# A change to a kernel

A Trainium2 kernel in Tile. Each change is traced through the code before it is run; then its result is given, and at the end why.

## The inputs

From the reference program:

~~~python
D_MODEL = 1024
BATCH = 1
SEQ = 512
DEPTH = 2
NUM_META = 16
MIX_WIDTH = D_MODEL
ATTN_HEADS = D_MODEL // 256
QK_NOPE_DIM = 128
QK_ROPE_DIM = 64
V_HEAD_DIM = 128
Q_LORA_RANK = 3 * D_MODEL // 8
KV_LORA_RANK = D_MODEL // 4
ATTN_WIDTH = ATTN_HEADS * V_HEAD_DIM
ATTN_SCALE = 1.0 / math.sqrt(QK_NOPE_DIM + QK_ROPE_DIM)
ROPE_THETA = 10000.0
Q_BLOCK = 128
SSM_WIDTH = MIX_WIDTH - ATTN_WIDTH
SSM_GROUP = 16
SSM_GROUPS = SSM_WIDTH // SSM_GROUP
SSM_STATE = 64
SSM_CHUNK = 128
DT_MIN = 0.001
DT_MAX = 0.1
IN_WIDTH = Q_LORA_RANK + KV_LORA_RANK + QK_ROPE_DIM + SSM_WIDTH
FFN_HIDDEN = -(-8 * D_MODEL // (3 * 256)) * 256
RMS_EPS = 1e-6
kernel_name = "hymba_mla_s5_hybrid_block"
~~~

The reference program's inputs, by name, type and shape:

~~~text
x: float32 [1, 512, 1024]
meta_tokens: float32 [16, 1024]
norm_mix_g: float32 [2, 1024]
w_in: float32 [2, 1024, 1216]
q_norm_g: float32 [2, 384]
w_uq: float32 [2, 384, 768]
kv_norm_g: float32 [2, 256]
w_ukv: float32 [2, 256, 1024]
ssm_a_re: float32 [2, 32, 64]
ssm_a_im: float32 [2, 32, 64]
ssm_log_dt: float32 [2, 32]
ssm_b_re: float32 [2, 32, 64, 16]
ssm_b_im: float32 [2, 32, 64, 16]
ssm_c_re: float32 [2, 32, 16, 64]
ssm_c_im: float32 [2, 32, 16, 64]
ssm_d: float32 [2, 512]
w_glu: float32 [2, 512, 512]
attn_out_g: float32 [2, 512]
ssm_out_g: float32 [2, 512]
w_o: float32 [2, 1024, 1024]
norm_ffn_g: float32 [2, 1024]
w_gate: float32 [2, 1024, 2816]
w_up: float32 [2, 1024, 2816]
w_down: float32 [2, 2816, 1024]
final_norm_g: float32 [1024]
~~~

## The kernel

This version passes the check below. Parts that the changes do not touch are left out, as marked.

~~~python
import math
from contextlib import ExitStack
import numpy as np
import concourse.bass as bass
import concourse.tile as tile
from concourse import mybir
from concourse._compat import with_exitstack
F32 = mybir.dt.float32
F32R = mybir.dt.float32r
BF16 = mybir.dt.bfloat16
I32 = mybir.dt.int32
AF = mybir.ActivationFunctionType
# ... lines 13 to 15 left out
SEQ = 512
DEPTH = 2
NM = 16
L = SEQ + NM
HALF = L // 2
NH = 4
# ... lines 22 to 37 stand in the diff
for _n, _k in (("mix", 8), ("q", 3), ("kv", 2), ("attn", 4), ("ssm", 4), ("ffn", 8), ("d", 4)):
    GAIN[_n] = (_c, _k)
    _c += _k
GAINS_L = _c
GAINS = GAINS_L * DEPTH + 8
@with_exitstack
def trunk(ctx: ExitStack, tc: tile.TileContext, A, out, dbg=None):
    nc = tc.nc
# ... lines 46 to 63 stand in the diff
        return ps.tile([128, 2, 512], F32, tag="acc", name=name)
    def halves(ap):
        return ap.rearrange("p (a b) -> p a b", a=2)
    def pv(p):
        return p[:, :, 0:HALF]
    def dump(name, ap):
        if name in dbg:
            nc.sync.dma_start(dbg[name], ap)
    def tt(e, o, a, b, op):
        e.tensor_tensor(out=o, in0=a, in1=b, op=op)
    def mul(e, o, a, b):
        tt(e, o, a, b, ALU.mult)
    h = []
    for k in range(8):
        t = cp.tile([128, L], F32, name=f"h{k}")
        nc.sync.dma_start(t, A["hT"][:, k, :])
        h.append(t)
    cst = cp.tile([128, 386], F32, name="cst")
    nc.scalar.dma_start(cst, A["cst"])
    gains = cp.tile([128, GAINS], F32, name="gains")
    nc.scalar.dma_start(gains, A["gains"])
    ident, ones = cst[:, 0:128], cst[:, 128:256]
    sneg, spos = cst[:, 384:385], cst[:, 385:386]
    rope = cp.tile([128, 2 * L], F32, name="rope")
# ... lines 88 to 93 left out
    def gain(l, n, k):
        c, _ = GAIN[n]
        c += l * GAINS_L + k
        return gains[:, c:c + 1]
    def wload(src, lo_on=V):
        n = src.shape[-1]
        raw = wp.tile([128, WC], F32, tag="raw", name="raw", bufs=3)
        nc.sync.dma_start(raw[:, :n], src)
        hi = wp.tile([128, WC], F32R, tag="whi", name="whi")
        lo = wp.tile([128, WC], F32R, tag="wlo", name="wlo")
        S.copy(hi[:, :n], raw[:, :n])
        tt(lo_on, lo[:, :n], raw[:, :n], hi[:, :n].bitcast(F32), ALU.subtract)
        return hi, lo
# ... lines 107 to 115 left out
    def linear(xs, src, evac, lo_on=V, ms=None):
        K = len(xs)
        per = src.shape[-1] // (K * 128)
        late = None
        for c in range(src.shape[0]) if ms is None else ms:
            w = wload(src[c], lo_on)
            for i in range(per):
                acc = acc2()
                product(acc, w, i * K * 128, xs)
                if late is not None:
                    evac(*late)
                late = c * per + i, acc
                yield
        evac(*late)
        yield
    def run(g):
        for _ in g:
            pass
    def split(dst, src, scale=None):
        hi, lo = dst
        if scale is None:
            S.copy(hi, src)
            tt(V, lo, src, hi.bitcast(F32), ALU.subtract)
        else:
# ... lines 140 to 154 stand in the diff
        V.tensor_scalar(out=y.bitcast(I32), in0=t.bitcast(I32), scalar1=-1, scalar2=0x5F3759DF, op0=ALU.mult, op1=ALU.add)
        for _ in range(3):
            mul(V, t, y, y)
# ... lines 158 to 165 stand in the diff
        S.activation(halves(row), acc[0:1, :, 0:HALF], AF.Copy, scale=1.0 / n, bias=eps)
        w = np_.tile([NC, 3 * CT], F32, tag="nw", name="nw", bufs=2)
        m, y, t = (w[:, i * CT:(i + 1) * CT] for i in range(3))
        nc.sync.dma_start(m, row)
        rsqrt(y, t, m)
# ... lines 171 to 177 stand in the diff
            nc.sync.dma_start(cols[:, 1:5], d[:, 16:L].rearrange("a (i p) -> p (a i)", p=128))
        return r
# ... lines 180 to 189 stand in the diff
        def rnd(o, x, c):
            E.tensor_scalar(out=o, in0=x, scalar1=c, scalar2=MAGIC, op0=ALU.mult, op1=ALU.add)
            E.tensor_scalar(out=o, in0=o, scalar1=-MAGIC, scalar2=None, op0=ALU.add)
        def stt(o, a, s, b, op0, op1):
            E.scalar_tensor_tensor(out=o, in0=a, scalar=s, in1=b, op0=op0, op1=op1)
        def exp(o, x):
            n, r, s = small("n"), small("r"), small("s")
            xc = small("xc")
            E.tensor_scalar(out=xc, in0=x, scalar1=-87.0, scalar2=88.0, op0=ALU.max, op1=ALU.min)
            rnd(n, xc, 1.4426950408889634)
            stt(r, n, -0.693359375, xc, ALU.mult, ALU.add)
            stt(r, n, 2.12194440e-4, r, ALU.mult, ALU.add)
# ... lines 202 to 208 stand in the diff
            stt(o, s, 1.0, e.bitcast(F32), ALU.add, ALU.mult)
        dt, mag, x, th = small("dt"), small("mag"), small("x"), small("th")
        exp(dt, ldt)
        yield
        mul(E, x, lr, dt)
        exp(mag, x)
        yield
        mul(E, th, li, dt)
        k, r, z, s, c = (small(n) for n in ("k", "r", "z", "s", "c"))
        rnd(k, th, 2.0 / math.pi)
# ... lines 219 to 230 left out
        yield
        m, am, b = small("m"), small("am"), small("b")
        rnd(m, k, 0.25)
        stt(m, m, -4.0, k, ALU.mult, ALU.add)
        stt(am, m, -1.0, m, ALU.mult, ALU.max)
        E.tensor_scalar(out=b, in0=am, scalar1=-1.0, scalar2=2.0, op0=ALU.mult, op1=ALU.add)
        mul(E, b, b, m)
        E.tensor_scalar(out=am, in0=am, scalar1=-1.0, scalar2=1.0, op0=ALU.mult, op1=ALU.add)
        cs, sn, t = small("cs"), small("sn"), small("t")
        mul(E, cs, am, c)
        mul(E, t, b, s)
        tt(E, cs, cs, t, ALU.subtract)
        mul(E, sn, am, s)
# ... lines 244 to 256 stand in the diff
            t1 = tq[:, 0:n]
            dr, di, ar, ai = re[:, d:d + n], im[:, d:d + n], re[:, a0:a0 + n], im[:, a0:a0 + n]
            mul(E, dr, ar, br)
            mul(E, t1, ai, bi)
            tt(E, dr, dr, t1, ALU.subtract)
            mul(E, di, ar, bi)
            mul(E, t1, ai, br)
            tt(E, di, di, t1, ALU.add)
        cmul(pr, pi, 2, 1, 1, pr[:, 1], pi[:, 1])
        cmul(pr, pi, 3, 2, 1, pr[:, 2], pi[:, 2])
        cmul(pr, pi, 5, 4, 1, pr[:, 4], pi[:, 4])
        yield
        nr, den, u = small("nr"), small("den"), small("u")
        CR, CI = small("CR"), small("CI")
        ni = pi[:, 1]
        E.tensor_scalar(out=nr, in0=pr[:, 1], scalar1=-1.0, scalar2=None, op0=ALU.add)
        mul(E, den, lr, lr)
        mul(E, u, li, li)
        tt(E, den, den, u, ALU.add)
        V.reciprocal(out=den, in_=den)
        mul(E, CR, nr, lr)
        mul(E, u, ni, li)
        tt(E, CR, CR, u, ALU.add)
        mul(E, CR, CR, den)
        mul(E, CI, ni, lr)
# ... lines 282 to 293 stand in the diff
            S.activation(pir[:, j], pi[:, 7 - j], AF.Copy, scale=sneg)
        S.activation(pr, pr, AF.Copy, scale=spos)
        S.activation(pi, pi, AF.Copy, scale=-1.0)
        yield
        mag8 = cp.tile([128, NL], F32, tag="mag8", name="mag8", bufs=DEPTH)
        mul(E, mag8, mag, mag)
        mul(E, mag8, mag8, mag8)
        mul(E, mag8, mag8, mag8)
        def square(dr, di, ar, ai):
            q = small("q")
            mul(E, q, ai, ai)
            mul(E, dr, ar, ar)
            tt(E, dr, dr, q, ALU.subtract)
            stt(di, ar, 2.0, ai, ALU.mult, ALU.mult)
        def power2(a, n):
            for i in range(n):
                b2 = small("e0"), small("e1")
# ... lines 311 to 318 stand in the diff
        E.tensor_scalar(out=a[1], in0=a[1], scalar1=sneg, scalar2=None, op0=ALU.mult)
        for x, n in ((lo, 3), (hi, 4)):
            E.memset(x[0][:, 0], 1.0)
# ... lines 322 to 330 left out
            yield
        prm["mag8", l] = mag8
        prm.update(prr=prr, pir=pir, CR=CRk, CIn=CIn, CIp=CIp, prs=pr, pim=pi, lo=lo, hi=hi)
    def prep_tables(l, q, ea, eb):
        gs = slice(q * 8, q * 8 + 8)
        def big(ap, ax, n):
            return ap[:, :, gs].rearrange("p t g -> p g t").unsqueeze(ax).to_broadcast([128, 8, 9, 8])
        hi = [big(x, 3, 9) for x in prm["hi"]]
        lo = [big(x, 2, 8) for x in prm["lo"]]
# ... lines 340 to 346 stand in the diff
            nc.sync.dma_start(dst[:, x * 8 * TW:(x + 1) * 8 * TW], t)
            yield
        mats["tab", l, q] = dst
# ... lines 350 to 356 stand in the diff
            return ap[:, gs].unsqueeze(2).to_broadcast([128, 4, HC])
        bb1, bb2, t = (raw[:, i * 64:(i + 1) * 64].rearrange("p (g h) -> p g h", g=4) for i in (4, 5, 6))
        for o, x, y, ci in ((bb1, b1, b2, "CIn"), (bb2, b2, b1, "CIp")):
            mul(ea, o, x, bh(prm["CR"]))
            mul(ea, t, y, bh(prm[ci]))
            tt(ea, o, o, t, ALU.add)
        yield
        def power(E, dst, tmp, x1, x2, p1, p2, n):
            def bt(ap):
                return ap.unsqueeze(2).to_broadcast([128, 4, n, HC])
            def bp(ap):
                return ap[:, :, gs].rearrange("p t g -> p g t").unsqueeze(3).to_broadcast([128, 4, n, HC])
            mul(E, dst, bt(x1), bp(p1))
# ... lines 370 to 387 stand in the diff
        mats["c8", l, u] = dst
# ... lines 389 to 395 stand in the diff
        mats["k", l, u] = dst
        yield
    def prep(l, ea, eb):
        yield from prep_small(l)
        for q in range(4):
            yield from prep_quarter(l, q, ea, eb)
    def prep_quarter(l, q, ea, eb):
        yield from prep_tables(l, q, ea, eb)
        for u in range(2):
            yield from prep_mats(l, q * 2 + u, ea, eb)
# ... lines 406 to 412 stand in the diff
                split((x[:, 0], x[:, 1]), h[k], gain(self.l, self.n, k))
                self.xs.append(x)
            self.sq.add(h[k])
        def R(self):
# ... lines 417 to 511 stand in the diff
                S.copy(sw[b * 32:(b + 1) * 32], src[(b ^ 1) * 32:((b ^ 1) + 1) * 32])
            mul(V, src, src, rcos)
            mul(V, sw, sw, rsin)
            tt(V, src, src, sw, ALU.add)
            split((dst[:, 0], dst[:, 1]), src)
        ud = [dp.tile([CT, 128, NC], F32, name=f"ud{l}_{q}") for q in range(4)]
# ... lines 518 to 529 stand in the diff
            tt(V, halves(t), pv(acc), halves(R()), ALU.mult)
            if m == 6:
                rope_to(kr, t)
                return
            if m < 6:
                i, xs2, sq, g = m - 4, ckv, sqkv, "kv"
            else:
# ... lines 537 to 588 stand in the diff
            Pw, off = wide("P"), 0
            for i in range(5):
                n, w = (16 if i == 0 else 128), ends[i]
                acc = acc2("sc")
                spans = [(0, 0, max(256, w))] if i < 4 else [(0, 0, HALF), (1, HALF, HALF)]
                qs = slice(tt0[i], tt0[i] + 128)
                for a, s0, sn in spans:
                    o, ks = acc[:, a, 0:sn], slice(s0, s0 + sn)
                    for j, (qi, ki) in enumerate(((0, 0), (0, 1), (1, 0))):
                        T.matmul(o, qn[hd][:, qi, qs], kn[hd][:, ki, ks], start=j == 0, stop=False)
                        T.matmul(o, qr[hd // 2][rows, qi, qs], kr[rows, ki, ks], start=False,
                                 stop=j == 2 and i == 4 and a == 0)
                dg = acc[:, 0, 0:16] if i == 0 else acc[:, 0, w - 128:w] if i < 4 else acc[:, 1, 136:264]
                mw = 16 if i == 0 else 128
                T.matmul(dg, identb, maskb[:, 0:mw], start=False, stop=True)
                sv = acc[0:n, 0, 0:w] if i < 4 else acc[0:n, :, 0:HALF]
                Pi = Pw[:, off:off + w]
                off += w
                po = Pi[0:n, 0:w] if i < 4 else halves(Pi)[0:n]
                st3 = np_.tile([128, 4], F32, tag="st", name="st")
                V.tensor_reduce(out=st3[0:n, 0:1], in_=sv, axis=AX.X if i < 4 else AX.XY, op=ALU.max)
                V.tensor_scalar(out=st3[0:n, 1:2], in0=st3[0:n, 0:1], scalar1=-SCALE, scalar2=None, op0=ALU.mult)
                S.activation(po, sv, AF.Exp, bias=st3[0:n, 1:2], scale=SCALE, accum_out=st3[0:n, 2:3])
                V.reciprocal(out=st3[0:n, 3:4], in_=st3[0:n, 2:3])
                V.tensor_scalar(out=Pi[0:n, 0:w], in0=Pi[0:n, 0:w], scalar1=st3[0:n, 3:4], scalar2=None, op0=ALU.mult)
                Ps.append(Pi)
                yield
        def values(hd, Ps):
            tiles = [pair("PT") for _ in range(4)]
            PT = [tiles[0], tiles[1], tiles[2], tiles[3], tiles[3]]
# ... lines 619 to 621 left out
            for j in range(5):
                sn, s0 = (16 if j == 0 else 128), tt0[j]
                pt = acc2("ptr")
                for i in range(j, 5):
                    n = 16 if i == 0 else 128
                    o = pt[0:sn, 1, 256:272] if i == 0 else pt[0:sn, (i - 1) // 2, ((i - 1) % 2) * 128:((i - 1) % 2) * 128 + 128]
                    T.transpose(o, Ps[i][0:n, s0:s0 + sn], ident[0:n, 0:n])
                x = PT[j]
                def part(c0, c1, src):
                    n = src.shape[0]
                    v = (lambda ap: ap) if len(src.shape) == 2 else halves
                    split((v(x[0:n, 0, c0:c1]), v(x[0:n, 1, c0:c1])), src)
                if j < 2:
                    part(0, 512, pt[0:sn, :, 0:256])
                    if j == 0:
                        part(512, 528, pt[0:sn, 1, 256:272])
# ... lines 638 to 644 left out
                yield
            acc = acc2("pvo")
            for a in range(2):
                js = range(3) if a == 0 else range(5)
                for j in js:
                    sn = 16 if j == 0 else 128
# ... lines 651 to 688 stand in the diff
            if not Ra:
                Ra.append(rnorm(sqa.acc, 512))
            t = single("wo")
            tt(V, halves(t), pv(acc), halves(Ra[0]), ALU.mult)
            tt(P, h[m], h[m], t, ALU.add)
        Rs = []
        def ev_ssm(m, acc):
            if not Rs:
                Rs.append(rnorm(sqs.acc, 512, 16 * EPS))
            t = single("wo")
            tt(V, halves(t), pv(acc), halves(Rs[0]), ALU.mult)
            hv = h[m].rearrange("p (c j) -> p j c", j=CT)
# ... lines 701 to 709 stand in the diff
        R2 = []
        def ev_up(i, ga, ua, hid):
            if not R2:
                R2.append(single("R2"))
                S.activation(R2[0], nf.R(), AF.Copy, scale=0.5)
            gt = wide("g")
            g, th = gt[:, 0:L], gt[:, L:2 * L]
            tt(V, halves(g), pv(ga), halves(nf.R()), ALU.mult)
            S.activation(th, g, AF.Tanh, scale=0.5)
            V.scalar_tensor_tensor(out=g, in0=th, scalar=1.0, in1=g, op0=ALU.add, op1=ALU.mult)
            tt(V, halves(th), pv(ua), halves(R2[0]), ALU.mult)
            mul(V, g, g, th)
# ... lines 722 to 727 stand in the diff
            last = t0 + ph == NHT
            for i in range(t0, t0 + ph):
# ... lines 730 to 735 stand in the diff
                ev_up(i, ga, ua, hid)
                step(nxt, 2)
            for m in range(8):
                w = wload(A["w_down"][l, m][:, t0 * 128:(t0 + ph) * 128])
                acc = acc2("da")
                product(acc, w, 0, hid)
                tt(V, halves(h[m]), pv(acc), halves(h[m]), ALU.add)
                if last:
# ... lines 744 to 749 stand in the diff
    for k in range(8):
        norms_in[0].add(k)
    for l in range(DEPTH):
        layer(l, norms_in[l], norms_in[l + 1], prep(l + 1, P, P) if l + 1 < DEPTH else iter(()))
    sq = norms_in[DEPTH].sq
    acc = acc2("nacc")
    for a in range(2):
        T.matmul(acc[:, a, 0:HALF], ones, sq.acc[:, a * HALF:(a + 1) * HALF], start=True, stop=True)
    m, y, t = single("fm"), single("fy"), single("ft")
    V.tensor_scalar(out=halves(m), in0=pv(acc), scalar1=1.0 / D, scalar2=EPS, op0=ALU.mult, op1=ALU.add)
    rsqrt(y, t, m)
    for k in range(8):
        o = single("o")
        V.scalar_tensor_tensor(out=o, in0=h[k], scalar=gains[:, GAINS_L * DEPTH + k:GAINS_L * DEPTH + k + 1], in1=y,
                               op0=ALU.mult, op1=ALU.mult)
        nc.sync.dma_start(out[:, k, :], o[:, NM:])
def _tiles(w, per):
    l, k, m = w.shape
    k, m = k // 128, m // 128
    w = w.reshape(l, k, 128, m // per, per, 128).transpose(0, 3, 2, 4, 1, 5)
    return np.ascontiguousarray(w).reshape(l, m // per, 128, per * k * 128)
def _constants():
    cst = np.zeros((128, 386), np.float32)
    cst[:, 0:128] = np.eye(128)
    cst[:, 128:256] = 1.0
    cst[:, 256:384] = np.where(np.arange(128)[None, :] <= np.arange(128)[:, None], 0.0, -1e30)
    cst[:, 384] = np.where(np.arange(128) < 64, -1.0, 1.0)
    cst[:, 385] = -cst[:, 384]
    inv = (1.0 / (np.float32(10000.0) ** (np.arange(0, 64, 2, dtype=np.float32) / np.float32(64)))).astype(np.float32)
    ang = np.arange(L, dtype=np.float32)[:, None] * inv[None, :]
    c, s = np.cos(ang).T, np.sin(ang).T
    rope = np.concatenate([np.concatenate([c, c, c, c]), np.concatenate([-s, s, -s, s])], axis=1).astype(np.float32)
    return cst, np.ascontiguousarray(rope)
def _layout(i):
    perm = np.arange(512).reshape(4, 8, 16).transpose(0, 2, 1).reshape(-1)
    a = {}
    h0 = np.concatenate([i["meta_tokens"], i["x"][0]], axis=0)
    a["hT"] = np.ascontiguousarray(h0.T.reshape(8, 128, L).transpose(1, 0, 2))
    w = i["w_in"]
    kr = w[:, :, 640:704]
# ... lines 790 to 801 stand in the diff
    a["w_gate"] = _tiles(i["w_gate"], 1)
    a["w_up"] = _tiles(i["w_up"], 1)
    a["w_down"] = _tiles(i["w_down"], 1)
    def col(v, k):
        return v.reshape(k, 128).T
    g = []
    for l in range(DEPTH):
        g += [col(i["norm_mix_g"][l], 8), col(i["q_norm_g"][l], 3), col(i["kv_norm_g"][l], 2), col(i["attn_out_g"][l], 4),
              col(i["ssm_out_g"][l][perm], 4), col(i["norm_ffn_g"][l], 8), col(i["ssm_d"][l][perm], 4)]
    g.append(col(i["final_norm_g"], 8))
    a["gains"] = np.concatenate(g, axis=1)
    re, im = (np.concatenate([x, x], axis=2).transpose(0, 2, 1) for x in (i["ssm_a_re"], i["ssm_a_im"]))
    dt = np.broadcast_to(i["ssm_log_dt"][:, None, :], (DEPTH, 128, G))
    a["ssmp"] = np.concatenate([re, im, dt], axis=2)
    def gph(x):
        return x.transpose(0, 2, 1, 3).reshape(DEPTH, 64, 8, 64).transpose(0, 2, 1, 3)
    br, bi = gph(i["ssm_b_re"]), gph(i["ssm_b_im"])
    cr, ci = gph(i["ssm_c_re"].transpose(0, 1, 3, 2)), gph(i["ssm_c_im"].transpose(0, 1, 3, 2))
    top = np.concatenate([br, bi, cr, ci], axis=3)
    bot = np.concatenate([bi, br, ci, cr], axis=3)
    a["ssmbc"] = np.concatenate([top, bot], axis=2)
    a["cst"], a["rope"] = _constants()
    return {k: np.ascontiguousarray(v) for k, v in a.items()}
def build(arrays, debug=()):
    import concourse.bacc as bacc
    nc = bacc.Bacc("TRN2", target_bir_lowering=False, num_devices=1)
    A = {k: nc.dram_tensor(k, v.shape, mybir.dt.from_np(v.dtype), kind="ExternalInput").ap() for k, v in arrays.items()}
# ... lines 829 to 840 left out
~~~

## The check

Each version is built for the chip and then run in the instruction-level simulator with its race detector on. The run must end, and the outputs must be finite and agree with the reference within bounds. A version can fail by a data race, a semaphore race, a deadlock, NaN or inf, wrong values, a read of memory that it has not written, or a refusal by the build. The simulator fills memory that was never written with NaN and refuses most reads of bytes that still belong to an earlier tile. Tile gives a tile its slot at its first write; tiles of one tag take their slots in the order in which the code first writes them, while other ready work may be reordered; a deadlock over slots is found when the kernel is built. The race detector takes semaphore waits and drains, with what follows from them, as order. Queue order serves between TensorE's matmuls and transposes, except in the row-tile case below; on another engine it does not order a compute instruction's write after an earlier compute instruction's read, whatever the distance. It also counts as data races, when nothing orders them, two engines on one PSUM bank and 32-partition quadrant, reads included; two matmuls from different row tiles of one tiling mode into one bank and quadrant; and two Pool instructions in which different Q7 cores both read or both write the same 16 partitions, the cores being counted from each operand's start partition. A wait on an engine's compute instruction covers its earlier compute instructions. Most reads of SBUF or PSUM bytes last written under another tensor's name are refused, padding included.

## Change 1, to the kernel above

~~~diff
--- before.py
+++ after.py
@@ -22,16 +22,18 @@
 G = 32
 HC = 16
 CT = 8
+PAIRS = 16
+SINGLES = 7
 NC = L // CT
 FFN = 2816
 NHT = FFN // 128
 EPS = 1e-6
 SCALE = 1.0 / math.sqrt(192.0)
 FFN_PHASES = (8, 7, 7)
-WEAVE = ((2, 2, 1), (1, 1, 1))
+WEAVE = ((7, 2, 1), (1, 1, 1))
 MAGIC = 12582912.0
 WC = 1024
-SW = 576
+SW = 528
 TW = 72
 GAIN = {}
 _c = 0
@@ -46,18 +48,25 @@
     dbg = dbg or {}
     def pool(name, bufs=1, **kw):
         return ctx.enter_context(tc.tile_pool(name=name, bufs=bufs, **kw))
-    cp, wp, pp, gp = pool("cp"), pool("wp", 2), pool("pp", 21), pool("gp", 4)
-    sp, qp, tp, np_ = pool("sp", 6), pool("qp", 11), pool("tp", 18), pool("np", 12)
+    cp, wp, pp = pool("cp"), pool("wp", 2), pool("pp", PAIRS)
+    sp, vp, np_ = pool("sp", SINGLES), pool("vp", 6), pool("np", 8)
     ps, ps1 = pool("ps", 3, space=bass.MemoryType.PSUM), pool("ps1", 2, space=bass.MemoryType.PSUM)
     dp = pool("dp", space=bass.MemoryType.DRAM)
     V, S, P, T = nc.vector, nc.scalar, nc.gpsimd, nc.tensor
     def pair(name):
         return pp.tile([128, 2, L], F32R, tag="pair", name=name)
-    def single(name, w=L, p=sp):
-        t = p.tile([128, SW], F32, tag="single", name=name)
-        return t[:, :w]
-    def side(name, w=L):
-        return single(name, w, qp)
+    def single(name):
+        return sp.tile([128, L], F32, tag="single", name=name)
+    scope = {}
+    def enter(n):
+        leave()
+        scope["cm"] = tc.tile_pool(name=f"{n}{len(mats)}", bufs=1)
+        scope["p"] = scope["cm"].__enter__()
+    def leave():
+        if "cm" in scope:
+            scope.pop("cm").__exit__(None, None, None)
+    def side(tag, w, bufs, name=None, dt=F32):
+        return scope["p"].tile([128, w], dt, tag=tag, name=name or tag, bufs=bufs)
     def wide(name):
         return sp.tile([128, 1360], F32, tag="wide", name=name, bufs=2)
     def acc2(name="acc"):
@@ -140,15 +149,14 @@
             S.activation(hi, src, AF.Copy, scale=scale)
             V.scalar_tensor_tensor(out=lo, in0=src, scalar=scale, in1=hi.bitcast(F32), op0=ALU.mult, op1=ALU.subtract)
     class Squares:
-        def __init__(self, name, get=single, on=V):
-            self.acc, self.name, self.get, self.on = None, name, get, on
-        def add(self, src):
+        def __init__(self, on=V):
+            self.acc, self.on = None, on
+        def add(self, src, spare=False):
+            t = src if spare else single("sq")
+            S.activation(t, src, AF.Square)
             if self.acc is None:
-                self.acc = self.get(self.name)
-                S.activation(self.acc, src, AF.Square)
+                self.acc = t
             else:
-                t = self.get(self.name + "t")
-                S.activation(t, src, AF.Square)
                 tt(self.on, self.acc, self.acc, t, ALU.add)
     def rsqrt(y, t, m):
         V.tensor_single_scalar(out=t.bitcast(I32), in_=m.bitcast(I32), scalar=1, op=ALU.logical_shift_right)
@@ -158,8 +166,8 @@
             V.scalar_tensor_tensor(out=t, in0=t, scalar=-0.5, in1=m, op0=ALU.mult, op1=ALU.mult)
             V.scalar_tensor_tensor(out=y, in0=t, scalar=1.5, in1=y, op0=ALU.add, op1=ALU.mult)
     norms = [0]
-    def rnorm(sq, n, eps=EPS, get=single, cols=None):
-        row = single("row")[0:1]
+    def rnorm(sq, n, eps=EPS, cols=None):
+        row = np_.tile([1, L], F32, tag="row", name="row", bufs=1)
         acc = acc2("nacc")
         for a in range(2):
             T.matmul(acc[0:1, a, 0:HALF], ones[:, 0:1], sq[:, a * HALF:(a + 1) * HALF], start=True, stop=True)
@@ -171,7 +179,7 @@
         d = dp.tile([1, L], F32, name=f"norm{norms[0]}")
         norms[0] += 1
         nc.sync.dma_start(d, y)
-        r = get("nr")
+        r = single("nr")
         nc.sync.dma_start(r, d.to_broadcast([128, L]))
         if cols is not None:
             nc.sync.dma_start(cols[0:16, 0:1], d[:, 0:16].rearrange("a p -> p a"))
@@ -180,10 +188,10 @@
     NL = G
     prm, mats = {}, {}
     def small(name):
-        return tp.tile([128, NL], F32, tag="small", name=name)
+        return side("small", NL, 24, name)
     def prep_small(l):
         E = V
-        raw = side("ssmp", 3 * NL)
+        raw = side("ssmp", 3 * NL, 1)
         nc.scalar.dma_start(raw, A["ssmp"][l])
         lr, li, ldt = small("lr"), raw[:, NL:2 * NL], raw[:, 2 * NL:3 * NL]
         E.tensor_scalar(out=lr, in0=raw[:, 0:NL], scalar1=-1e-4, scalar2=None, op0=ALU.min)
@@ -202,7 +210,7 @@
             E.tensor_scalar(out=s, in0=r, scalar1=1.0 / 5040, scalar2=None, op0=ALU.mult)
             for c in (1.0 / 720, 1.0 / 120, 1.0 / 24, 1.0 / 6, 0.5, 1.0):
                 stt(s, s, c, r, ALU.add, ALU.mult)
-            e = tp.tile([128, NL], I32, tag="int", name="e", bufs=2)
+            e = side("int", NL, 2, "e", I32)
             E.tensor_scalar(out=n, in0=n, scalar1=127.0, scalar2=None, op0=ALU.add)
             V.tensor_copy(e, n)
             V.tensor_single_scalar(out=e, in_=e, scalar=23, op=ALU.logical_shift_left)
@@ -244,13 +252,13 @@
         mul(E, t, b, c)
         tt(E, sn, sn, t, ALU.add)
         yield
-        pw = side("pw", 18 * NL)
+        pw = side("pw", 18 * NL, 1)
         pr, pi = (x.rearrange("p (t g) -> p t g", t=9) for x in (pw[:, 0:9 * NL], pw[:, 9 * NL:18 * NL]))
         E.memset(pr[:, 0], 1.0)
         E.memset(pi[:, 0], 0.0)
         mul(E, pr[:, 1], mag, cs)
         mul(E, pi[:, 1], mag, sn)
-        tq = tp.tile([128, 4 * NL], F32, tag="tq", name="tq", bufs=2)
+        tq = side("tq", 4 * NL, 2)
         tq = tq.rearrange("p (t g) -> p t g", t=4)
         def cmul(re, im, d, n, a0, br, bi):
             br, bi = (x.unsqueeze(1).to_broadcast([128, n, NL]) for x in (br, bi))
@@ -282,12 +290,12 @@
         mul(E, u, nr, li)
         tt(E, CI, CI, u, ALU.subtract)
         mul(E, CI, CI, den)
-        cc = tp.tile([128, 4 * NL], F32, tag="cc", name="cc", bufs=1)
+        cc = side("cc", 3 * NL, 1)
         CRk, CIn, CIp = (cc[:, i * NL:(i + 1) * NL] for i in range(3))
         V.tensor_copy(CRk, CR)
         E.tensor_scalar(out=CIn, in0=CI, scalar1=sneg, scalar2=None, op0=ALU.mult)
         E.tensor_scalar(out=CIp, in0=CI, scalar1=spos, scalar2=None, op0=ALU.mult)
-        pf = side("pf", 16 * NL)
+        pf = side("pf", 16 * NL, 1)
         prr, pir = (x.rearrange("p (t g) -> p t g", t=8) for x in (pf[:, 0:8 * NL], pf[:, 8 * NL:16 * NL]))
         for j in range(8):
             S.copy(prr[:, j], pr[:, 7 - j])
@@ -311,8 +319,8 @@
                 square(*b2, *a)
                 a = b2
             return a
-        lo_ = side("el", 16 * NL)
-        hi_ = side("eh", 18 * NL)
+        lo_ = side("el", 16 * NL, 1)
+        hi_ = side("eh", 18 * NL, 1)
         lo = [x.rearrange("p (t g) -> p t g", t=8) for x in (lo_[:, 0:8 * NL], lo_[:, 8 * NL:16 * NL])]
         hi = [x.rearrange("p (t g) -> p t g", t=9) for x in (hi_[:, 0:9 * NL], hi_[:, 9 * NL:18 * NL])]
         a = power2((cs, sn), 3)
@@ -340,7 +348,7 @@
         v = lambda ap: ap.rearrange("p (g a b) -> p g a b", g=8, b=8)
         dst = dp.tile([128, 2 * 8 * TW], F32, name=f"tab{l}_{q}")
         for x, E in ((0, ea), (1, eb)):
-            t, c = side("tab", 8 * TW), side("tabt", 8 * TW)
+            t, c = (side(f"tab{x}", 8 * TW, 2, n) for n in ("tab", "tabt"))
             mul(E, v(t), hi[0], lo[x])
             mul(E, v(c), hi[1], lo[1 - x])
             tt(E, t, t, c, ALU.add if x else ALU.subtract)
@@ -350,7 +358,7 @@
     def prep_mats(l, u, ea, eb):
         g0 = u * 4
         gs = slice(g0, g0 + 4)
-        raw = side("bc", 512)
+        raw = side("bc", 448, 2)
         nc.scalar.dma_start(raw[:, 0:256], A["ssmbc"][l, u])
         b1, b2, c1, c2 = (raw[:, i * 64:(i + 1) * 64].rearrange("p (g h) -> p g h", g=4) for i in range(4))
         def bh(ap):
@@ -370,18 +378,18 @@
             mul(E, tmp, bt(x2), bp(p2))
             tt(E, dst, dst, tmp, ALU.add)
         v4 = lambda ap: ap.rearrange("p (g t h) -> p g t h", g=4, h=HC)
-        X, tmp = side("X", 512), side("Xt", 512)
+        X, tmp = side("X", 512, 4), side("X", 512, 4, "Xt")
         power(ea, v4(X), v4(tmp), bb1, bb2, prm["prr"], prm["pir"], 8)
         pt = ps1.tile([128, 512], F32, tag="one", name="pt")
         for g in range(4):
             T.transpose(pt[:, g * 128:(g + 1) * 128], X[:, g * 128:(g + 1) * 128], ident)
-        XT = side("XT", 512)
+        XT = tmp
         S.copy(XT, pt)
         dst = dp.tile([128, 512], F32, name=f"xt{l}_{u}")
         nc.sync.dma_start(dst, XT)
         mats["xt", l, u] = dst
         yield
-        C, tmp = side("C", 576), side("Ct", 576)
+        C, tmp = side("C", 576, 3), side("C", 576, 3, "Ct")
         power(eb, v4(C), v4(tmp), c1, c2, prm["prs"], prm["pim"], 9)
         dst = dp.tile([128, 4, 128], F32, name=f"c8{l}_{u}")
         nc.sync.dma_start(dst, C.rearrange("p (g w) -> p g w", g=4)[:, :, 16:144])
@@ -389,7 +397,7 @@
         pk = ps1.tile([128, 512], F32, tag="one", name="pk")
         for g in range(4):
             T.matmul(pk[0:16, g * 128:(g + 1) * 128], bb1[:, g, :], C[:, g * 144:g * 144 + 128], start=True, stop=True)
-        K = side("K", 512)
+        K = tmp[:, 0:512]
         S.copy(K[0:16], pk[0:16])
         dst = dp.tile([16, 512], F32, name=f"k{l}_{u}")
         nc.sync.dma_start(dst, K[0:16])
@@ -406,7 +414,7 @@
     class Normed:
         def __init__(self, l, n):
             self.l, self.n, self.xs, self.r = l, n, [], None
-            self.sq = Squares("sq")
+            self.sq = Squares()
         def add(self, k):
             if self.n is not None:
                 x = pair("x")
@@ -417,95 +425,99 @@
             if self.r is None:
                 self.r = rnorm(self.sq.acc, D)
             return self.r
-    def ssm_states(l, q, ud):
-        U = side("U")
-        nc.sync.dma_start(U.rearrange("p (g c) -> p g c", c=NC), ud[q].rearrange("j (h g) c -> (j h) g c", h=HC))
-        ct, st = side("ct", 8 * TW), side("st", 8 * TW)
-        for x, t in enumerate((ct, st)):
-            nc.sync.dma_start(t, mats["tab", l, q][:, x * 8 * TW:(x + 1) * 8 * TW])
-        gc = lambda ap: ap.rearrange("p (g c) -> p g c", c=TW)[:, :, 0:NC]
-        g3 = lambda ap: ap.rearrange("p (g c) -> p g c", c=NC)
-        v, t = side("v"), side("vt")
-        for hf in range(2):
-            xt = side("xt", 512)
-            nc.sync.dma_start(xt, mats["xt", l, q * 2 + hf])
-            va = ps1.tile([128, 512], F32, tag="one", name="va")
-            for i in range(4):
-                g = hf * 4 + i
-                T.matmul(va[:, i * NC:(i + 1) * NC], xt[:, i * 128:(i + 1) * 128], U[:, g * NC:(g + 1) * NC], start=True, stop=True)
-            va, gs = g3(va[:, 0:HALF]), slice(hf * 4, hf * 4 + 4)
-            for b in (0, 64):
-                o = 64 - b
-                mul(V, g3(t)[o:o + 64, gs], va[b:b + 64], gc(st)[b:b + 64, gs])
-            mul(V, g3(v)[:, gs], va, gc(ct)[:, gs])
-        yield
-        tt(V, v, v, t, ALU.add)
-        z = t
-        for g in range(8):
-            m8 = prm["mag8", l][:, q * 8 + g:q * 8 + g + 1].to_broadcast([128, NC])
-            V.tensor_tensor_scan(g3(z)[:, g], m8, g3(v)[:, g], 0.0, ALU.mult, ALU.add)
-        yield
+    gc = lambda ap: ap.rearrange("p (g c) -> p g c", c=NC)
+    def ssm_states(l, u, ud):
+        q, hf = divmod(u, 2)
+        U = side("U", HALF, 4)
+        nc.sync.dma_start(gc(U), ud[q].rearrange("j (h g) c -> (j h) g c", h=HC)[:, hf * 4:hf * 4 + 4, :])
+        xt = side("xt", 512, 2)
+        nc.sync.dma_start(xt, mats["xt", l, u])
+        tab = side("cs", 8 * TW, 2)
+        nc.sync.dma_start(tab.rearrange("p (x w) -> p x w", x=2),
+                          mats["tab", l, q].rearrange("p (x w) -> p x w", x=2)[:, :, hf * 4 * TW:(hf + 1) * 4 * TW])
+        ct, st = (tab[:, x * 4 * TW:(x + 1) * 4 * TW].rearrange("p (g c) -> p g c", c=TW)[:, :, 0:NC] for x in range(2))
+        va = ps1.tile([128, 512], F32, tag="one", name="va")
+        for i in range(4):
+            T.matmul(va[:, i * NC:(i + 1) * NC], xt[:, i * 128:(i + 1) * 128], U[:, i * NC:(i + 1) * NC], start=True, stop=True)
+        va = gc(va[:, 0:HALF])
+        yield
+        v, t = side("v", HALF, 3), side("v", HALF, 3, "vt")
         for b in (0, 64):
             o = 64 - b
-            mul(V, g3(v)[o:o + 64], g3(z)[b:b + 64], gc(st)[b:b + 64])
-        mul(V, gc(ct), g3(z), gc(ct))
-        sv = t
-        s3 = g3(sv)
+            mul(V, gc(t)[o:o + 64], va[b:b + 64], st[b:b + 64])
+        mul(V, gc(v), va, ct)
+        tt(V, v, v, t, ALU.add)
+        sv = side("S", HALF, 4)
+        z, s3 = gc(t), gc(sv)
+        for i in range(4):
+            g = u * 4 + i
+            m8 = prm["mag8", l][:, g:g + 1].to_broadcast([128, NC])
+            V.tensor_tensor_scan(z[:, i], m8, gc(v)[:, i], 0.0, ALU.mult, ALU.add)
+        yield
+        for b in (0, 64):
+            o = 64 - b
+            mul(V, gc(v)[o:o + 64], z[b:b + 64], st[b:b + 64])
+        mul(V, ct, z, ct)
         P.memset(s3[:, :, 0:1], 0.0)
-        tt(V, s3[:, :, 1:NC], gc(ct)[:, :, 0:NC - 1], g3(v)[:, :, 0:NC - 1], ALU.subtract)
-        dump(f"S{l}_{q}", sv)
+        tt(V, s3[:, :, 1:NC], ct[:, :, 0:NC - 1], gc(v)[:, :, 0:NC - 1], ALU.subtract)
         yield
         return U, sv
-    def ssm_out(l, q, U, sv, ud, yd, G2):
-        ys = side("ys")
-        for hf in range(2):
-            mt = side("mt", 512)
-            mt3 = mt.rearrange("p (g w) -> p g w", g=4)
-            P.memset(mt, 0.0)
-            kd = mats["k", l, q * 2 + hf].rearrange("p (g w) -> p g w", g=4)
-            for i in range(8):
-                nc.sync.dma_start(mt3[i * 16:(i + 1) * 16, :, i * 16:128], kd[:, :, 0:128 - 16 * i])
-            c8 = side("c8", 512)
-            nc.sync.dma_start(c8, mats["c8", l, q * 2 + hf].rearrange("p g w -> p (g w)"))
-            ya = ps1.tile([128, 512], F32, tag="one", name="ya")
-            for i in range(4):
-                g = hf * 4 + i
-                o = ya[:, i * NC:(i + 1) * NC]
-                T.matmul(o, mt3[:, i, :], U[:, g * NC:(g + 1) * NC], start=True, stop=False)
-                T.matmul(o, c8[:, i * 128:(i + 1) * 128], sv[:, g * NC:(g + 1) * NC], start=False, stop=True)
-            S.copy(ys[:, hf * HALF:(hf + 1) * HALF], ya[:, 0:HALF])
-        nc.sync.dma_start(yd[q].rearrange("j (h g) c -> (j h) g c", h=HC), ys.rearrange("p (g c) -> p g c", c=NC))
-        yield
-        y, u = side("y"), side("u2")
+    def ssm_out(l, u, U, sv, yd):
+        q, hf = divmod(u, 2)
+        mt = side("mt", 512, 2)
+        mt3 = mt.rearrange("p (g w) -> p g w", g=4)
+        P.memset(mt, 0.0)
+        kd = mats["k", l, u].rearrange("p (g w) -> p g w", g=4)
+        for i in range(8):
+            nc.sync.dma_start(mt3[i * 16:(i + 1) * 16, :, i * 16:128], kd[:, :, 0:128 - 16 * i])
+        c8 = side("c8", 512, 2)
+        nc.sync.dma_start(c8, mats["c8", l, u].rearrange("p g w -> p (g w)"))
+        ya = ps1.tile([128, 512], F32, tag="one", name="ya")
+        for i in range(4):
+            c = slice(i * NC, (i + 1) * NC)
+            T.matmul(ya[:, c], mt3[:, i, :], U[:, c], start=True, stop=False)
+            T.matmul(ya[:, c], c8[:, i * 128:(i + 1) * 128], sv[:, c], start=False, stop=True)
+        ys = side("ys", HALF, 2)
+        S.copy(ys, ya[:, 0:HALF])
+        nc.sync.dma_start(yd[q].rearrange("j (h g) c -> (j h) g c", h=HC)[:, hf * 4:hf * 4 + 4, :], gc(ys))
+        yield
+    def ssm_gelu(l, q, ud, yd, G2):
+        y, t = side("y", L, 2), side("y", L, 2, "u2")
         nc.sync.dma_start(y.rearrange("p (j c) -> p j c", j=CT), yd[q].rearrange("j p c -> p j c"))
-        nc.sync.dma_start(u.rearrange("p (j c) -> p j c", j=CT), ud[q].rearrange("j p c -> p j c"))
-        V.scalar_tensor_tensor(out=y, in0=u, scalar=gain(l, "d", q), in1=y, op0=ALU.mult, op1=ALU.add)
-        t = u
+        nc.sync.dma_start(t.rearrange("p (j c) -> p j c", j=CT), ud[q].rearrange("j p c -> p j c"))
+        V.scalar_tensor_tensor(out=y, in0=t, scalar=gain(l, "d", q), in1=y, op0=ALU.mult, op1=ALU.add)
         S.activation(t, y, AF.Square)
         S.activation(t, t, AF.Copy, scale=0.044715, bias=1.0)
         mul(V, t, t, y)
         S.activation(t, t, AF.Tanh, scale=math.sqrt(2.0 / math.pi))
         V.scalar_tensor_tensor(out=t, in0=t, scalar=1.0, in1=y, op0=ALU.add, op1=ALU.mult)
-        x = gp.tile([128, 2, L], F32R, tag="g2", name="G2")
+        x = scope["p"].tile([128, 2, L], F32R, tag="g2", name="G2", bufs=4)
         split((x[:, 0], x[:, 1]), t)
         G2.append(x)
         dump(f"g{l}_{q}", t)
         yield
-    def ssm(l, ud, yd, G2, ready):
-        if l == 0:
-            yield from prep_small(0)
-        for q in range(4):
-            if l == 0:
-                yield from prep_quarter(l, q, V, P)
-            while q not in ready:
-                yield
-            U, sv = yield from ssm_states(l, q, ud)
-            yield from ssm_out(l, q, U, sv, ud, yd, G2)
+    def ssm(l, ud, yd, G2):
+        st = {}
+        def states(u):
+            st[u] = yield from ssm_states(l, u, ud)
+        for i in range(10):
+            gens = []
+            if i < 8:
+                gens.append(states(i))
+            if 1 <= i <= 8:
+                gens.append(ssm_out(l, i - 1, *st.pop(i - 1), yd))
+            if i >= 3 and i % 2 == 1:
+                gens.append(ssm_gelu(l, (i - 3) // 2, ud, yd, G2))
+            while gens:
+                for g in list(gens):
+                    if next(g, gens) is gens:
+                        gens.remove(g)
+                    yield
     def layer(l, nin, nout, nxt):
         R = nin.R
         cq, ckv = [None] * 3, [None] * 2
         kr = pair("kr")
-        sqq, sqkv = Squares("sqq", on=P), Squares("sqkv", on=P)
+        sqq, sqkv = Squares(P), Squares(P)
         def rope_to(dst, src):
             sw = single("sw")
             for b in range(4):
@@ -518,12 +530,11 @@
         yd = [dp.tile([CT, 128, NC], F32, name=f"yd{l}_{q}") for q in range(4)]
         def ev_in(m, acc):
             if m < 4:
-                u = side("u")
+                u = single("u")
                 perm = "p a (c j) -> p a c j"
                 tt(V, u.rearrange("p (j a c) -> p a c j", a=2, j=CT), pv(acc).rearrange(perm, j=CT),
                    halves(R()).rearrange(perm, j=CT), ALU.mult)
                 nc.sync.dma_start(ud[m].rearrange("j p c -> p j c"), u.rearrange("p (j c) -> p j c", j=CT))
-                ready.add(m)
                 dump(f"u{l}_{m}", u)
                 return
             t = single("z")
@@ -537,52 +548,62 @@
                 i, xs2, sq, g = m - 7, cq, sqq, "q"
             x = pair("c" + g)
             split((x[:, 0], x[:, 1]), t, gain(l, g, i))
-            sq.add(t)
+            sq.add(t, True)
             xs2[i] = x
-        G2 = []
-        ready = set()
-        sd = ssm(l, ud, yd, G2, ready)
-        ra, rb, rc = WEAVE[l]
         def step(g, n=1):
             for _ in range(n):
                 next(g, None)
-        for m in linear(nin.xs, A["w_in"][l], ev_in, P):
-            step(sd, ra)
+        ra, rb, rc = WEAVE[l]
+        first = prep(0, V, P) if l == 0 else iter(())
+        if l == 0:
+            enter("prep")
+        for m, _ in enumerate(linear(nin.xs, A["w_in"][l], ev_in, P)):
+            if m == 0:
+                nin.R()
+            step(first, ra)
+        run(first)
+        enter("side")
+        G2 = []
+        sd = ssm(l, ud, yd, G2)
         rv = np_.tile([128, 5], F32, tag="rv", name="rv", bufs=1)
         Rkv = rnorm(sqkv.acc, 256, cols=rv)
         Rq = rnorm(sqq.acc, 384)
         tt0 = [0, 16, 144, 272, 400]
         kn, qn, qr = [None] * 4, [None] * 4, [None] * 2
-        def scaled(dst, r):
-            def ev(m, acc):
-                t = single("z")
-                tt(V, halves(t), pv(acc), halves(r), ALU.mult)
-                x = pair("qk")
-                if m >= 4:
-                    rope_to(x, t)
-                    qr[m - 4] = x
-                else:
-                    split((x[:, 0], x[:, 1]), t)
-                    dst[m] = x
-            return ev
-        for _ in linear(ckv, A["w_uk"][l], scaled(kn, Rkv), P):
-            step(sd, rb)
-        vs = []
-        wv = wload(A["w_uv"][l], P)
-        for i in range(5):
-            n = 16 if i == 0 else 128
-            pvv = acc2("pvv")[:, 0]
-            for k in range(2):
-                for j, (xi, wt) in enumerate(((0, wv[0]), (0, wv[1]), (1, wv[0]))):
-                    T.matmul(pvv, ckv[k][:, xi, tt0[i]:tt0[i] + 128], wt[:, k * 512:(k + 1) * 512],
-                             start=k == 0 and j == 0, stop=k == 1 and j == 2)
-            x = pair("v")
-            split((x[0:n, 0, 0:512], x[0:n, 1, 0:512]), pvv[0:n], rv[0:n, i:i + 1])
-            vs.append(x)
-            step(sd, rb)
-        for _ in linear(cq, A["w_uq"][l], scaled(qn, Rq), P):
-            step(sd, rb)
-        am, sqa = [], Squares("sqa", on=P)
+        def ev_k(m, acc):
+            t = single("z")
+            tt(V, halves(t), pv(acc), halves(Rkv), ALU.mult)
+            kn[m] = pair("k")
+            split((kn[m][:, 0], kn[m][:, 1]), t)
+        def ev_q(m, acc):
+            t = single("z")
+            tt(V, halves(t), pv(acc), halves(Rq), ALU.mult)
+            x = pair("q")
+            if m % 3 == 2:
+                rope_to(x, t)
+                qr[m // 3] = x
+            else:
+                split((x[:, 0], x[:, 1]), t)
+                qn[m // 3 * 2 + m % 3] = x
+        vs = {}
+        def values_of(hp):
+            wv = wload(A["w_uv"][l, hp], P)
+            for i in range(5):
+                n = 16 if i == 0 else 128
+                pvv = acc2("pvv")[:, 0, 0:256]
+                for k in range(2):
+                    for j, (xi, wt) in enumerate(((0, wv[0]), (0, wv[1]), (1, wv[0]))):
+                        T.matmul(pvv, ckv[k][:, xi, tt0[i]:tt0[i] + 128], wt[:, k * 256:(k + 1) * 256],
+                                 start=k == 0 and j == 0, stop=k == 1 and j == 2)
+                x = vp.tile([128, 2, 256], F32R, tag="v", name="v")
+                split((x[0:n, 0], x[0:n, 1]), pvv[0:n], rv[0:n, i:i + 1])
+                vs[hp, i] = x
+                yield
+        def qkv(hp):
+            yield from linear(ckv, A["w_uk"][l], ev_k, P, (hp,))
+            yield from linear(cq, A["w_uq"][l], ev_q, P, range(hp * 3, hp * 3 + 3))
+            yield from values_of(hp)
+        am, sqa = [], Squares(P)
         ends = [16, 144, 272, 400, 528]
         def scores(hd, Ps):
             rows = slice(64 * (hd % 2), 64 * (hd % 2) + 64)
@@ -651,38 +672,43 @@
                     w = 272 if j == 0 and a == 1 else 256
                     c = a * 256 - (256 if j == 3 else 0)
                     for z, (vi, pi) in enumerate(((0, 0), (0, 1), (1, 0))):
-                        T.matmul(acc[:, a, 0:w], vs[j][0:sn, vi, hd * 128:(hd + 1) * 128], PT[j][0:sn, pi, c:c + w],
+                        T.matmul(acc[:, a, 0:w], vs[hd // 2, j][0:sn, vi, hd % 2 * 128:hd % 2 * 128 + 128], PT[j][0:sn, pi, c:c + w],
                                  start=j == 0 and z == 0, stop=j == js[-1] and z == 2)
             ao = single("ao")
             S.copy(halves(ao[:, 16:528]), acc[:, :, 0:256])
             S.copy(ao[:, 0:16], acc[:, 1, 256:272])
             x = pair("am")
             split((x[:, 0], x[:, 1]), ao, gain(l, "attn", hd))
-            sqa.add(ao)
+            dump(f"ao{l}_{hd}", ao)
+            sqa.add(ao, True)
             am.append(x)
-            dump(f"ao{l}_{hd}", ao)
             yield
-        old = iter(())
-        for hd in range(NH):
-            Ps = []
-            new = scores(hd, Ps)
-            for _ in range(6):
-                step(new)
-                step(old)
-                step(sd, rc)
-            old = values(hd, Ps)
-        for _ in old:
-            step(sd, rc)
+        def weave(*gens):
+            gens = list(gens)
+            while gens:
+                for g in list(gens):
+                    if next(g, gens) is gens:
+                        gens.remove(g)
+                    step(sd, rc)
+        Ps = [[] for _ in range(NH)]
+        for _ in qkv(0):
+            step(sd, rb)
+        weave(scores(0, Ps[0]))
+        more = qkv(1)
+        weave(scores(1, Ps[1]), more, values(0, Ps[0]))
+        weave(scores(2, Ps[2]), values(1, Ps[1]))
+        weave(scores(3, Ps[3]), values(2, Ps[2]))
+        weave(values(3, Ps[3]))
         run(sd)
-        sm, sqs = [], Squares("sqs", on=P)
+        sm, sqs = [], Squares(P)
         def ev_glu(m, acc):
             th, g2 = single("gl"), single("g2")
             S.activation(halves(th), pv(acc), AF.Tanh, scale=0.25)
             tt(P, g2, G2[m][:, 0].bitcast(F32), G2[m][:, 1].bitcast(F32), ALU.add)
             V.scalar_tensor_tensor(out=g2, in0=th, scalar=1.0, in1=g2, op0=ALU.add, op1=ALU.mult)
-            sqs.add(g2)
             x = pair("sm")
             split((x[:, 0], x[:, 1]), g2, gain(l, "ssm", m))
+            sqs.add(g2, True)
             sm.append(x)
         Ra = []
         def ev_attn(m, acc):
@@ -701,9 +727,9 @@
             tt(V, hv, hv, t.rearrange("p (j c) -> p j c", j=CT), ALU.add)
             nf.add(m)
         nf = Normed(l, "ffn")
-        run(linear(am, A["w_oa"][l], ev_attn, V, (0, 1)))
         run(linear(G2, A["w_glu"][l], ev_glu, P))
-        run(linear(am, A["w_oa"][l], ev_attn, V, (2, 3)))
+        leave()
+        run(linear(am, A["w_oa"][l], ev_attn, V))
         run(linear(sm, A["w_os"][l], ev_ssm, V))
         for k in range(8):
             dump(f"hm{l}_{k}", h[k])
@@ -722,6 +748,8 @@
             x = pair("hid")
             split((x[:, 0], x[:, 1]), g)
             hid.append(x)
+        if l + 1 < DEPTH:
+            enter("prep")
         t0 = 0
         for ph in FFN_PHASES:
             hid = []
@@ -730,6 +758,7 @@
                 wg = wload(A["w_gate"][l, i])
                 ga = acc2("ga")
                 product(ga, wg, 0, nf.xs)
+                nf.R()
                 wu = wload(A["w_up"][l, i])
                 ua = acc2("ua")
                 product(ua, wu, 0, nf.xs)
@@ -744,6 +773,7 @@
                     nout.add(m)
             t0 += ph
         run(nxt)
+        leave()
         for k in range(8):
             dump(f"hf{l}_{k}", h[k])
     norms_in = [Normed(0, "mix"), Normed(1, "mix"), Normed(None, None)]
@@ -790,12 +820,13 @@
     cols = np.concatenate([w[:, :, 704:][:, :, perm], w[:, :, 384:640], kr, kr, w[:, :, 0:384]], axis=2)
     a["w_in"] = _tiles(cols, 1)
     q = i["w_uq"].reshape(DEPTH, 384, 4, 192)
-    cols = np.concatenate([q[..., :128].reshape(DEPTH, 384, 512), q[..., 128:].reshape(DEPTH, 384, 256)], axis=2)
-    a["w_uq"] = _tiles(cols, 2)
+    cols = np.concatenate(
+        [q[:, :, g:g + 2, c:c + n].reshape(DEPTH, 384, 2 * n) for g in (0, 2) for c, n in ((0, 128), (128, 64))], axis=2)
+    a["w_uq"] = _tiles(cols, 1)
     kv = i["w_ukv"].reshape(DEPTH, 256, 4, 256)
-    a["w_uk"] = _tiles(np.ascontiguousarray(kv[..., :128]).reshape(DEPTH, 256, 512), 4)
-    v = np.ascontiguousarray(kv[..., 128:]).reshape(DEPTH, 2, 128, 512)
-    a["w_uv"] = np.ascontiguousarray(v.transpose(0, 2, 1, 3)).reshape(DEPTH, 128, 1024)
+    a["w_uk"] = _tiles(np.ascontiguousarray(kv[..., :128]).reshape(DEPTH, 256, 512), 2)
+    v = kv[..., 128:].reshape(DEPTH, 2, 128, 2, 256)
+    a["w_uv"] = v.transpose(0, 3, 2, 1, 4).reshape(DEPTH, 2, 128, 512)
     a["w_glu"] = _tiles(i["w_glu"][:, perm][:, :, perm], 2)
     a["w_oa"] = _tiles(i["w_o"][:, :512], 2)
     a["w_os"] = _tiles(i["w_o"][:, 512:][:, perm], 2)
~~~

### Trace

1. The diff, in order.
 - Constants: PAIRS 16, SINGLES 7, WEAVE, SW 528.
 - Pools: `pp` 16, `sp` 7, new `vp` 6, `np` 8. `gp`, `qp` and `tp` go. A scoped pool is reached through `enter`/`leave`/`side`.
 - `Squares.add(src, spare)` may square in place. `rnorm` takes its row from `np_` and its result from `single`.
 - Prep tiles move to `side` tags; `XT` and `K` reuse `tmp`.
 - SSM is split by u (8 half quarters), with `ssm_gelu` per q.
 - `layer`: prep is drained first; `qkv(hp)` works per head pair; v tiles are [128,2,256] in `vp`; scores and values go through `weave`.
 - GLU now precedes `w_oa`; FFN opens the "prep" scope.
 - Host layouts of `w_uq`, `w_uk`, `w_uv` change.

2. Space, in bytes per partition.
 - `cp`: h 8×2112 = 16896, cst 1544, gains 74×4 = 296, rope 4224, mag8 256, together 23216.
 - `wp`: 3×4096 + 4×4096 = 28672. `pp`: 16×4224 = 67584. `sp`: 7×2112 + 2×5440 = 25664. `vp`: 6×2048 = 12288.
 - `np`: row 2112, st 256, nw 192, rv 32, together 2592. Fixed sum: 160016.
 - Side scope: U 4224, xt 4096, cs 4608, v 3168, S 4224, mt 4096, c8 4096, ys 2112, y 4224, g2 16896, together 51744. Total 211760.
 - The Trainium skill gives about 208 KiB usable, leaving about 1,200. Lines 88 to 93 may add constants such as `identb` and `maskb`; at two bytes each of 128 they take 512. It appears to fit, narrowly, with those lines left out.
 - The prep scope is smaller: small 3072, tab0 and tab1 9216, bc 3584, X 8192, C 6912 and the tables come to about 42 KB.

3. PSUM: `ps` has 3 slots of two banks and `ps1` 2 of one, all 8 banks. In `linear`, the evacuation follows the next product: late plus new plus an `nacc` inside `ev_attn` makes 3. That just fits.

4. Host layouts. `w_uk` gives c = hp, per = 512//256 = 2, so m = 0,1 then 2,3. `w_uq` has 6 tiles, two nope then one rope per pair; `m % 3 == 2` and `qn[m // 3 * 2 + m % 3]` match. `w_uv` becomes (l, hp, p, k·256), and `wt[:, k * 256:(k + 1) * 256]` reads it so. The indices agree.

5. Prep reuse. `raw` is 448 wide and slices 4, 5, 6 end at 448. `cc` is 3·NL with i up to 2. `XT = tmp` is overwritten after `power` has read it, and `K = tmp[:, 0:512]` lies in 576. The same tile names are kept, so Tile orders these writes after the earlier reads.

6. Does in-place squaring harm? `split((x[:, 0], x[:, 1]), t, gain(l, g, i))` stands before `sq.add(t, True)`, the dump of `ao` now precedes the add, and in `ev_glu` the split precedes it. The values read are the unsquared ones.

7. Singles, 7 slots. In the attention part Rkv, Rq, z, sw, the first `ao` (as sqa.acc) and a new `ao` make 6. In FFN the norm result, R2, the next acc and its temporary make 4. No overflow.

8. Pairs, 16 slots. FFN: 8 nf.xs plus 8 hid is exactly 16. At the second weave, kr, ckv 2, cq 3, kn1, qn1, qr0 make 9. Rounds 1 to 4 add PT 4 and kn2, kn3, reaching 15. In round 5 `scores(1)` issues its last block before qn2 is first written, so kn1, qn1 and qr0 can be released. All these waits point backward in code order.

9. v tiles: `vp.tile([128, 2, 256], F32R, tag="v", name="v")`, with `pool("vp", 6)`. Each `values_of(hp)` writes five. `qkv(0)` fills 5 slots with vs[0,0..4]. Who reads them last? `vs[hd // 2, j]` for hd = 0 and hd = 1, hence `values(0)` and `values(1)`.
 - `more = qkv(1)` runs inside `weave(scores(1, Ps[1]), more, values(0, Ps[0]))`, while `values(1)` begins only in the next `weave`.
 - Rounds for `more`: w_uk yields 3, w_uq 4, values_of 5, so values_of occupies rounds 8 to 12. By then scores(1) (5 yields) and values(0) (6) are finished.
 - i = 0: vs[1,0] takes slot 6. i = 1: vs[1,1] needs a seventh slot. None of vs[0,*] is released before the `pvo` matmuls of `values(1)`.

10. Could the scheduler run `values(1)` ahead, since unready work may be bypassed? Its `ptr` and `pvo` tiles are `acc2`, tag "acc", 3 slots, first written in code order. `pvv` is `acc2("pvv")` too. The pvv of i = 1 is held, because its only readers are in `split((x[0:n, 0], x[0:n, 1]), pvv[0:n], ...)`, whose first write needs the missing v slot. The pvv of i = 2 and i = 3 take the other two slots and are held alike, since v tiles are also first written in order. The pvv of i = 4 then waits, and every later `acc` tile (scores(2)'s `sc`, values(1)'s `ptr`, `pvo`) stands behind it.
 - Cycle: vs[1,1] waits for release of vs[0,j]; that waits for hd 1's `pvo`; that waits for an acc slot; that waits for the pvv of i = 1 to be evacuated; that waits for vs[1,1].
 - SSM work woven in uses `ps1` and frees nothing here.

11. Remaining places. Side slots: U 4 and S 4 hold unit i while unit i−1 is in `ssm_out`; `v` 3 covers two per unit with one spare, released backward. `G2` takes 4 `g2` slots, kept until GLU, and `leave()` comes after that loop. `small` at 24 cannot be fully counted because lines 219 to 230 and 322 to 330 are left out.

12. Weighing. The cycle in steps 9 and 10 holds on every schedule, since it rests on slot counts (10 v tiles, 6 slots) and tag order, and it occurs in layer 0. The space margin is narrow but sums below the limit; no race or wrong value was found. The forecast is a deadlock over slots, expected to be found during the build.

Verdict before the run: it deadlocks (chance of passing: 4 in 100).

### Result

The version deadlocked.

~~~text
DeadlockException: Deadlock detected!
Tile whi_2972 (needed by I-2974, InstTensorCopy from kernel.py::113) is waiting for a slot of tag 'whi' (without tag= or offset=, a tile's tag is its name) of pool 'wp' (bufs=2); all of that tag's slots are held by whi_2436, whi_2907.
Tile raw_3200 (needed by I-3201, InstDMACopy from kernel.py::110) is waiting for a slot of tag 'raw' (without tag= or offset=, a tile's tag is its name) of pool 'wp' (bufs=3); all of that tag's slots are held by raw_2970, raw_3057, raw_3138.
Tile pvv_2509 (needed by I-2510, InstMatmult from kernel.py::596) is waiting for a slot of tag 'acc' of pool 'ps' (bufs=3); all of that tag's slots are held by pvv_2455, pvv_2465, pvv_2499.
Tile v_2462 (needed by I-2463, InstActivation from kernel.py::149) is waiting for a slot of tag 'v' (without tag= or offset=, a tile's tag is its name) of pool 'vp' (bufs=6); all of that tag's slots are held by v_1731, v_1746, v_1791, v_1825, v_1835, v_2447.
If the tiles on a line above must be live at the same time, raise bufs= for their tag or give some of them another tag.
  line 868, in kernel: nc = build(arrays)
  line 862, in build: with tile.TileContext(nc, schedule_with_timeline_sim=True) as tc:
~~~

## Trying a fix

Steps 9 and 10 found it: v_2462 is vs[1,1], the six `v` slots hold vs[0,0] to vs[0,4] and v_2447, and three `pvv` hold `acc`. The `whi` and `raw` lines follow. `vp` at 10 needs 8192 bytes more; filling pair 1 after `values(1)` needs none.

~~~diff
--- before.py
+++ after.py
@@ -603,5 +603,6 @@
             yield from linear(ckv, A["w_uk"][l], ev_k, P, (hp,))
             yield from linear(cq, A["w_uq"][l], ev_q, P, range(hp * 3, hp * 3 + 3))
-            yield from values_of(hp)
+            if hp == 0:
+                yield from values_of(hp)
         am, sqa = [], Squares(P)
         ends = [16, 144, 272, 400, 528]
@@ -698,4 +699,5 @@
         weave(scores(1, Ps[1]), more, values(0, Ps[0]))
         weave(scores(2, Ps[2]), values(1, Ps[1]))
+        weave(values_of(1))
         weave(scores(3, Ps[3]), values(2, Ps[2]))
         weave(values(3, Ps[3]))
~~~

The second five v tiles now follow every reader of the first five, so their waits point backward, and `values(2)` still finds `vs[1, j]`. The two `ckv` pairs live longer: kr, ckv 2, kn 2, qn 2, qr1, am 2 and PT 4 make 14 of 16. `rv` also stays longer, in its one slot. No bytes are added. The narrow SBUF margin and the left-out constants remain the main risk, with any race that the deadlock hid. Chance of passing: 83 in 100.

The patched version passed the check.

The run confirms that the slot waits are gone and that no further fault shows in the check, so the longer-lived `ckv` and `rv` and the narrow space all fit. The patched version was not run on a chip. The patch cures the fault and keeps the six slots and the work per head pair. It gives up weaving `values_of(1)` with scores or values; in the code order only the last SSM steps of layer 1 stand beside it, since those of layer 0 are used up by then. The printed code shows no second place to mend.

## Why change 1 failed

The deciding rule comes from the check: tiles of one tag take their slots in the order in which the code first writes them. A slot is therefore sure to come free only if the readers that release it do not stand behind the waiting writer. Here they did, through a second tag: the `ptr` and `pvo` tiles of `values(1)` share "acc" with the blocked pvv tiles. Before the change, each layer made only five v tiles, each with all four heads, in the 21-slot `pp`.

On a chip. The build stops while the instructions are being ordered, so no program exists and nothing reaches a chip.

The trace in hindsight. The forecast of a deadlock was right, and steps 9 and 10 decided it. The 'whi' and 'raw' waits went unmentioned in the trace, but they look like consequences. Step 2's margin of about 1,200 bytes and step 11's `small` count rested partly on left-out lines. Step 2 also rounds `st` and `rv` up to 32 bytes but not `cst` and `gains`; rounded alike, its margin is 48 bytes smaller. The patched version changes no pool or slot count, so its pass settles that the space and these slots suffice for the check.

To carry over. When later work is woven ahead of earlier work, count the tiles of each tag live until the earlier work's last reader in code order. If they exceed the slots, check whether that reader waits for the blocked writers, through another tag's slots or in any other way.
